# A change to a kernel

A Trainium2 kernel in raw Bass. Each change is traced through the code before it is run; then its result is given, and at the end why.

## The inputs

From the reference program:

~~~python
D_MODEL = 2048
BATCH = 1
SEQ = 256
DEPTH = 2
N_HEADS = 32
HEAD_DIM = 64
SWA_KV_HEADS = 4
SWA_WINDOW = 128
Q_BLOCK = 128
NSA_KV_HEADS = 4
CMP_LEN = 32
CMP_STRIDE = 16
CMP_HIDDEN = 512
SEL_LEN = 64
SEL_TOPK = 16
NSA_WINDOW = 512
D_FF = 5632
CONV_WIDTH = 3
RMS_EPS = 1e-6
MASK_VALUE = -1e30
FORCE_VALUE = 1e30
N_MIXERS = 2
N_SWA_LAYERS = (DEPTH + 1) // 2
N_NSA_LAYERS = DEPTH // 2
SWA_IN = N_HEADS * HEAD_DIM + 2 * SWA_KV_HEADS * HEAD_DIM
NSA_IN = N_HEADS * HEAD_DIM + 6 * NSA_KV_HEADS * HEAD_DIM + 3 * N_HEADS
F32 = jnp.float32
kernel_name = 'hybrid_swa_sink_nsa_convffn'
_drawn_inputs = setup_inputs
def setup_inputs(seed: int = 0) -> dict:
    key = jax.random.key(seed)
    ks = iter(jax.random.split(key, 32))
    def rnd(shape, scale):
        return jax.random.normal(next(ks), shape, jnp.float32) * scale
    HD = N_HEADS * HEAD_DIM
    return {
        'x': rnd((BATCH, SEQ, D_MODEL), 1.0),
        'norm_g': 1.0 + rnd((DEPTH, 4, D_MODEL), 0.02),
        'swa_w_in': rnd((N_SWA_LAYERS, D_MODEL, SWA_IN), D_MODEL ** -0.5),
        'swa_b_in': rnd((N_SWA_LAYERS, SWA_IN), 0.02),
        'swa_sinks': rnd((N_SWA_LAYERS, N_HEADS), 0.5),
        'swa_w_o': rnd((N_SWA_LAYERS, HD, D_MODEL), HD ** -0.5),
        'swa_b_o': rnd((N_SWA_LAYERS, D_MODEL), 0.02),
        'nsa_w_in': rnd((N_NSA_LAYERS, D_MODEL, NSA_IN), D_MODEL ** -0.5),
        'nsa_cmp_pe': rnd((N_NSA_LAYERS, 2, CMP_LEN, HEAD_DIM), 0.1),
        'nsa_cmp_w1': rnd((N_NSA_LAYERS, 2, CMP_LEN * HEAD_DIM, CMP_HIDDEN), (CMP_LEN * HEAD_DIM) ** -0.5),
        'nsa_cmp_b1': rnd((N_NSA_LAYERS, 2, CMP_HIDDEN), 0.02),
        'nsa_cmp_w2': rnd((N_NSA_LAYERS, 2, CMP_HIDDEN, HEAD_DIM), CMP_HIDDEN ** -0.5),
        'nsa_cmp_b2': rnd((N_NSA_LAYERS, 2, HEAD_DIM), 0.02),
        'nsa_w_o': rnd((N_NSA_LAYERS, HD, D_MODEL), HD ** -0.5),
        'ffn_w_gate': rnd((DEPTH, D_MODEL, D_FF), D_MODEL ** -0.5),
        'ffn_w_up': rnd((DEPTH, D_MODEL, D_FF), D_MODEL ** -0.5),
        'ffn_conv_w': rnd((DEPTH, CONV_WIDTH, D_FF), CONV_WIDTH ** -0.5),
        'ffn_conv_b': rnd((DEPTH, D_FF), 0.02),
        'ffn_w_down': rnd((DEPTH, D_FF, D_MODEL), D_FF ** -0.5),
    }
def setup_inputs(seed=0):
    import zlib
    import numpy as np
    out = dict(_drawn_inputs(seed))
    spreads = {}
    factors = {'nsa_cmp_b1': 6.862, 'nsa_cmp_b2': 4.131, 'ffn_conv_b': 3.557}
    for name, (base, spread) in spreads.items():
        noise = np.random.default_rng([zlib.crc32(name.encode()), seed]).standard_normal(out[name].shape)
        drawn = base * np.exp(spread * noise) if base else spread * noise
        out[name] = jnp.asarray(drawn.astype(out[name].dtype))
    for name, factor in factors.items():
        out[name] = (out[name] * factor).astype(out[name].dtype)
    return out
~~~

## The kernel

This version passes the check below. Parts that the changes do not touch are left out, as marked.

~~~python
from contextlib import ExitStack
import numpy as np
import concourse.bass as bass
from concourse import mybir
F32 = mybir.dt.float32
F32R = mybir.dt.float32r
ALU = mybir.AluOpType
ACT = mybir.ActivationFunctionType
P = 128
S = 256
D = 2048
F = 5632
HD = 64
NH = 32
GROUPS = 4
HPG = NH // GROUPS
KT = D // P
FT = F // P
UNIT = 512
UT = UNIT // P
NF = F // UNIT
CK = 2
# ... lines 23 to 36 left out
KV0, Q0, O0, FF0, DN0 = 0, 1, 5, 9, 31
KC1, KS1, KW1, WK1, WV1, Q1, O1, FF1, DN1 = 35, 36, 37, 38, 39, 40, 44, 48, 70
UNITS = 74
MIXED = [(KS1, c) for c in range(4)] + [(u, c + d) for c in range(4) for u, d in ((KS1, 4), (WK1, 0))]
# ... lines 41 to 47 stand in the diff
FIRST_SLOT = 3
COMPRESSED, COMPRESSED_TURNED = -1, -2
LAST_SLOT = 47
PAIR_ORDER = [(0, c) for c in range(5)] + [(1, 0), (0, 5)] + [(1, c) for c in range(1, 6)] + [(0, 6), (0, 7), (1, 6), (1, 7)]
PARTS = [(0, 0), (0, 1), (1, 0), (1, 1)]
HELD = 3
# ... lines 54 to 59 stand in the diff
def first_chunk(u):
    longer = min(max(u - DN0, 0), 4) + min(max(u - DN1, 0), 4)
    return CH * u + (CHF - CH) * longer
CHUNKS = first_chunk(UNITS)
# ... lines 64 to 68 left out
def end_of(u):
    return first_chunk(u) + 14 if u in (O0, O1) else first_chunk(u + 1)
# ... lines 71 to 131 left out
def build_program(nc, x, gains, stream, b_in, b_o, sinks, conv, pe, b1, w2, b2k, b2v, w_gates, out):
    with ExitStack() as ctx:
# ... lines 134 to 137 left out
        sets = [ctx.enter_context(nc.psum_tensor(f"set{i}", [P, UT, 512], F32)) for i in range(2)]
# ... lines 139 to 141 left out
        norm_banks = [sets[0], sets[1], sets[0], sets[1], sets[1]]
# ... lines 143 to 177 left out
        with ExitStack() as c:
            hs = sb("hs", [KT, 2 * S], F32R, c)
# ... lines 180 to 256 left out
        hi_ready, lo_ready, chunk_used = sem("hi_ready"), sem("lo_ready"), sem("chunk_used")
        raw_first, hi_first, lo_first = sem("raw_first"), sem("hi_first"), sem("lo_first")
        h_hi_first, h_first = sem("h_hi_first"), sem("h_first")
        half_ready, evacuated = sem("half_ready"), sem("evacuated")
# ... lines 261 to 269 left out
        x_ready, x_turned, h_hi_ready, h_ready = sem("x_ready"), sem("x_turned"), sem("h_hi_ready"), sem("h_ready")
# ... lines 271 to 278 left out
        total_ready, recip_ready, probs_ready = sem("total_ready"), sem("recip_ready"), sem("probs_ready")
# ... lines 280 to 299 left out
        out_ready, out_done = sem("out_ready"), sem("out_done")
# ... lines 301 to 303 left out
        N_CONST = 9
        def items_before(layer, g=0):
            return (0 if layer == 0 else GROUPS * HPG) + g * len(attention_items(layer))
# ... lines 307 to 316 stand in the diff
            return c + 1 if n == 0 else CH + (CH - CK) * (n - 1) + c - CK + 1
        def x_count(n, c):
            return (CH - CK) * (n - 1) + c - CK + 1
        def group_pair(layer, m):
            return divmod(m, len(attention_pairs(layer)))
        def pair_heads(layer, m):
            return attention_pairs(layer)[group_pair(layer, m)[1]]
        def pair_item(layer, m):
            return attention_items(layer)[pair_heads(layer, m)[0]]
        def item(layer, m, h):
            g, n = group_pair(layer, m)
# ... lines 328 to 330 left out
        def scaled_item(layer, m, h):
            g, n = group_pair(layer, m)
            return item(layer, m, h) if layer == 0 else item(layer, m, h) - (g + 1)
# ... lines 334 to 345 left out
        def set_of(u):
            if u in (KV0, KC1):
# ... lines 348 to 350 left out
            base = next(b for b in (DN1, FF1, O1, DN0, FF0, O0) if u >= b)
# ... lines 352 to 359 left out
        def _(sp):
# ... lines 361 to 405 left out
            for n, (t, b) in enumerate(OUT_PARTS):
                if (t, b) == (1, 2):
                    sp.wait_ge(last_copied, 1)
                else:
                    sp.wait_ge(out_ready, n + 1 - (n == 7))
# ... lines 411 to 414 left out
        def _(pool):
# ... lines 416 to 483 left out
            def stack_pair(g, p):
                pool.wait_ge(turned_low, g + 1)
                if g > 0:
                    pool.wait_ge(o_ready, items_through(1, block_pairs(4 * (g - 1) + p)[1]))
                own = slice(p * PAIR_ROWS, (p + 1) * PAIR_ROWS)
                for k, part in enumerate((0, 1, 0)):
                    nc.gpsimd.tensor_copy(stack_c[k * PAIR_ROWS:(k + 1) * PAIR_ROWS, p, :],
                                          turned_c[own, part, :]).then_inc(stacked, 1)
                    pool.wait_ge(stacked, 3 * (UT * g + p) + k + 1)
            for layer in range(2):
                if layer == 1:
                    pool.wait_ge(chunk_used, first_chunk(KC1))
                    nc.gpsimd.memset(blocks[0][:, :, :, GROUPS * NC:HD].bitcast(F32), 0.0).then_inc(pads_ready, 1)
# ... lines 497 to 502 stand in the diff
                    pool.wait_ge(vc_rep_ready, 1)
                    mask_values()
                def normalize(m):
                    i, kind = pair_item(layer, m)
                    g = group_pair(layer, m)[0]
# ... lines 508 to 513 left out
                    for h, s in enumerate(pair_heads(layer, m)):
                        i, kind = attention_items(layer)[s]
                        if kind == "swa":
# ... lines 517 to 520 left out
                            nc.gpsimd.tensor_scalar(e[:, P:S], e[:, P:S], recip[:, n, h, 1:2], 1.0, ALU.mult,
                                                    ALU.mult).then_inc(probs_ready, 1)
# ... lines 523 to 528 left out
                        ins.then_inc(probs_ready, 1)
# ... lines 530 to 535 left out
                def next_bias(m):
                    g = group_pair(layer, m)[0]
                    if g == GROUPS - 1:
                        return
                    for h, s in enumerate(pair_heads(layer, m)):
                        i, kind = attention_items(layer)[s]
                        if kind == "sel":
                            continue
                        pool.wait_ge(scores_read, item(layer, m, h) + 1)
                        pool.sem_inc(passed_pool, 1)
# ... lines 546 to 560 stand in the diff
                ff = FF0 if layer == 0 else FF1
                pool.wait_ge(chunk_used, first_chunk(ff))
                nc.gpsimd.tensor_copy(cw[:].rearrange("p a b -> p (a b)"), conv_sb[:, layer, 0, :]).then_inc(cw_ready, 1)
# ... lines 564 to 568 left out
        def _(pe):
            mm = nc.tensor.matmul
            def chunk(c, last_c, g, slot, u, rhs, width, kt0, at, tile_before=None, spread=0):
                w = width
                for j in range(CK):
                    first, final = c == 0 and j == 0, c == last_c and j == CK - 1
                    r = rhs(kt0 + j)
                    def high(t):
                        cols = slice(j * UNIT + t * P, j * UNIT + (t + 1) * P)
                        return mm(sets[set_of(u)][:, t, 0:2 * w], whi[:, slot, cols], r, start=first, stop=final)
# ... lines 579 to 585 stand in the diff
                        for t in range(UT):
                            high(t)
                        pe.wait_ge(*((lo_first, 1) if c == 0 else (lo_ready, g + 1)))
                        for t in range(UT):
# ... lines 590 to 594 left out
                    for t in range(UT + 1):
                        if t < UT:
                            if tile_before and t % CK == 0:
                                tile_before(c * UT + j * CK + t // CK)
                            if c == 0 and j == 0 and at is not None:
                                pe.wait_ge(evacuated, at + t)
# ... lines 601 to 604 left out
                        if final:
                            if t < UT:
                                low(t)
                            if t > 0:
                                last = high(t - 1)
                        else:
                            if t < UT:
                                high(t)
                            if t > 0:
                                last = low(t - 1)
                last.then_inc(chunk_used, 1)
# ... lines 616 to 628 left out
            def token_chunk(u, k, source, c, g, tile_before=None):
# ... lines 630 to 634 left out
                for m, (j, t, i) in enumerate(turns):
# ... lines 636 to 639 left out
                    if kt == 0 and i == 0:
                        pe.wait_ge(evacuated, UT * (u if u == O1 else u - 1))
# ... lines 642 to 650 left out
                ins.then_inc(chunk_used, 1)
# ... lines 652 to 663 left out
            def last_tile(t, b, c):
                pe.wait_ge(last_x, c + 1 if t == 0 else CH + c - CK * SUMMED_BANKS + 1)
# ... lines 666 to 670 left out
            def last_bank(t, b):
                for c in (CK * b, CK * b + 1):
                    last_tile(t, b, c)
            def between_last(t, c, j):
                if (t, c, j) == (1, -1, 0):
                    last_bank(0, 0)
                if (t, c, j) == (1, -1, 1):
                    last_bank(0, 1)
            def last_chunks(u, k, source, n, between):
                for t in range(TT):
                    for c in range(n - HELD, n):
# ... lines 682 to 696 left out
                        if t == 1:
                            ins.then_inc(chunk_used, 1)
# ... lines 699 to 705 left out
            def turn_x(n, c):
# ... lines 707 to 710 left out
                else:
                    pe.wait_ge(x_ready, x_count(n, c))
                for kt in range(CK):
                    for t in range(TT):
                        if n == 0:
                            o = norm_banks[n][:, c % X_BANKS, t * S + kt * P:t * S + (kt + 1) * P]
                            src = xT[:, c * CK + kt, t * P:(t + 1) * P]
                        else:
                            o = norm_banks[n][:, turn_bank(c), kt * S + t * P:kt * S + (t + 1) * P]
                            src = x_sb[:, c, t, kt * P:(kt + 1) * P]
                        ins = nc.tensor.transpose(o, src, ident[:])
                ins.then_inc(x_turned, 1)
            def turn_part(n, c, t):
                pe.wait_ge(x_part, 4 * (n - 1) + CK * t + c + 1)
                for kt in range(CK):
                    ins = nc.tensor.transpose(turned_part(n, c, kt, t), x_sb[:, c, t, kt * P:(kt + 1) * P],
                                              ident[:])
                ins.then_inc(x_part_turned, 1)
            def between_norm(n):
                def between(t, c, j):
                    if (t, c, j) == (1, -1, 0):
                        turn_part(n, 0, 0)
                    if (t, c, j) == (1, -1, 1 if n == 1 else 0):
                        turn_part(n, 1, 0)
# ... lines 735 to 745 left out
            def first_chunks(n, u):
# ... lines 747 to 752 left out
                def high(c, j, tile, t):
                    return mm(tokens(sets[set_of(u)][:, tile, :], t), whi[:, (g + c) % RING, cols(j, tile)],
                              tokens(hs[:, CK * c + j, :], t), start=(c, j, t) == (0, 0, 0), stop=False)
                def high_both(c, j, tile):
                    return mm(sets[set_of(u)][:, tile, :], whi[:, (g + c) % RING, cols(j, tile)], hs[:, CK * c + j, :],
                              start=False, stop=False)
                def low(c, j, tile):
                    return mm(sets[set_of(u)][:, tile, S:2 * S], wlo[:, (g + c) % RING, cols(j, tile)], hs[:, CK * c + j, 0:S],
                              start=False, stop=False)
                def first_tokens(tiles):
                    for c, j in early:
                        pe.wait_ge(h_part, part_count(n, c, j, 0))
                        pe.wait_ge(hi_ready, g + c + 1)
                        for tile in tiles:
                            if (c, j) == (0, 0) and set_of(u) == 0 and tile != 1:
                                pe.wait_ge(evacuated, UT * (u - 1) + (CK * (tile - 1) if tile else 0))
                            high(c, j, tile, 0)
                first_tokens((0, 1, 2))
# ... lines 771 to 784 stand in the diff
                        last = low(0, j, tile)
                last.then_inc(chunk_used, 1)
                turn_x(n, CK)
                for j in range(CK):
                    pe.wait_ge(h_part, part_count(n, 1, j, 1))
                    for tile in range(UT):
                        if (1, j) in early:
                            high(1, j, tile, 1)
# ... lines 793 to 798 left out
                last.then_inc(chunk_used, 1)
# ... lines 800 to 802 left out
            def spread_r(n):
                if n == 0:
                    pe.wait_ge(post_in, 32)
                    nc.tensor.transpose(norm_banks[0][0:5 * KT, UT - 1, S:S + P], post_sb[:].rearrange("p a b -> p (a b)"),
                                        ident[:])
                pe.wait_ge(diag_ready, n + 1)
                mm(norm_banks[n][:, UT - 1, 0:S], ones[:], diag[:].rearrange("p a b -> p (a b)"), start=True,
                   stop=True).then_inc(r_spread, 1)
            def q_chunk(u, c, g, banks, tile_before=None):
                slot = g % RING
                for j in range(CK):
                    kt = CK * c + j
                    r = hs[:, kt, :]
# ... lines 816 to 819 left out
                    for n, (t, i) in enumerate(turns):
                        if tile_before and n % 6 == 0:
                            tile_before(c * UT + j * CK + n // 6)
                        if kt == 0 and n == 0:
                            if u in (Q0 + 1, KW1):
                                pe.wait_ge(rnorm_ready, 1 if u < KW1 else 3)
                            if u in (Q0 + 2, Q0 + 3):
                                pe.wait_ge(evacuated, UT * (u - 1))
                            if u in (Q1, Q1 + 1):
                                pe.wait_ge(evacuated, UT * ((KW1 if u == Q1 else KS1) + 1))
                        if kt == 0 and n in (0, 6) and u in (Q1 + 2, Q1 + 3):
                            pe.wait_ge(evacuated, UT * (u - 1) + (2 if n == 0 else 4))
# ... lines 832 to 839 left out
                ins.then_inc(chunk_used, 1)
# ... lines 841 to 847 left out
            def attention(layer, host):
# ... lines 849 to 854 left out
                def scores(m, n):
                    i, kind = pair_item(layer, m)
                    g = group_pair(layer, m)[0]
# ... lines 858 to 863 left out
                    if kind == "cmp":
                        for p in range(HPG // 2):
                            pe.wait_ge(evacuated, UT * (q0 + g) + p + 1)
# ... lines 867 to 870 left out
                    if kind == "swa":
                        pe.wait_ge(evacuated, UT * (q0 + g) + i // 2 + 1)
# ... lines 873 to 884 left out
                def turn(m, h):
# ... lines 886 to 888 left out
                    if pair_item(layer, m)[1] == "cmp":
                        pe.wait_ge(cmp_probs, group_pair(layer, m)[0] + 1)
# ... lines 891 to 893 left out
                    else:
                        pe.wait_ge(probs_ready, scaled_item(layer, m, h) + 1)
# ... lines 896 to 900 left out
                def outputs(m, n):
                    i, kind = pair_item(layer, m)
                    g = group_pair(layer, m)[0]
# ... lines 904 to 937 left out
                def blocks_before(tile):
                    for b, k in scoring[tile]:
# ... lines 940 to 943 left out
                        if b < BLOCKS and k in (0, 2):
                            pairs = block_pairs(b)
                            last_group = group_pair(layer, pairs[0])[0] == GROUPS - 1
# ... lines 947 to 965 left out
            def compress_chunk(u, c, g):
                n = u - WK1
                if c == 0:
                    pe.wait_ge(block_ready, n + 1)
                    pe.wait_ge(pads_ready, n + 1)
                    pe.wait_ge(evacuated, UT * (KC1 + 1))
# ... lines 972 to 978 left out
                ins.then_inc(chunk_used, 1)
# ... lines 980 to 986 left out
            def gate_products(c):
                o = sets[1][0:96, 1, :]
                if c == 0:
                    pe.wait_ge(wg_ready, 1)
                    pe.wait_ge(evacuated, UT * (KC1 + 1))
                for kt in (CK * c, CK * c + 1):
                    mm(o, wg_split[:, kt, 0, :], hs[:, kt, :], start=kt == 0, stop=False)
                    ins = mm(o[:, S:2 * S], wg_split[:, kt, 1, :], hs[:, kt, 0:S], start=False, stop=kt == KT - 1)
# ... lines 995 to 1051 left out
            for layer in range(2):
                q0, o0, ff, dn = ((Q0, O0, FF0, DN0), (Q1, O1, FF1, DN1))[layer]
                n = 2 * layer
                if layer == 0:
# ... lines 1056 to 1059 left out
                    unit(KV0, hs, waits=h_waits(n))
                else:
                    first_chunks(n, KC1)
                    unit(KC1, hs, waits=h_waits(n), done=CK)
# ... lines 1064 to 1081 left out
                unit(ff, hs, waits=h_waits(n), done=CK)
                spread_r(n)
                unit(ff + 1, hs, spread=n)
                with pe.Fori(0, NF - 1) as f:
                    for u in (ff + 2, ff + 3):
                        unit(u, hs, lp=(f, 2 * CH, 2 * UT))
                def hid_waits(c):
                    if c % 2 == 0 and c // 2 >= NF - 2:
                        pe.wait_ge(hid_ready, NF * layer + c // 2 + 1)
                    elif c == 0:
                        pe.wait_ge(hid_ready, NF * layer + NF - 2)
                for k in range(4):
# ... lines 1094 to 1112 stand in the diff
            def split(g0, more=0, turn=0):
                slot = g0 % RING
                act.wait_ge(raw_in[slot], turn + 16 * (g0 // RING + 1))
                if g0 >= RING:
                    act.wait_ge(chunk_used, more + (g0 - RING + 1))
                A(whi[:, slot, :], raw[:, slot, :], ACT.Copy).then_inc(hi_ready, 1)
            def loop_terms(lp):
                return (lp[0] * lp[1], lp[0] * (lp[1] // RING * 16), lp[0] * lp[2]) if lp else (0, 0, 0)
            def unit_first_half(u, lp=None, bias_of=None, scale=1.0, width=S, by_tile=False):
                more, _, more_e = loop_terms(lp)
                act.wait_ge(chunk_used, more + (first_chunk(u) + CH))
                st = set_of(u)
                if bias_of is None:
                    if scale == 1.0 and not by_tile:
                        A(half[:, st, :, 0:width], sets[st][:, :, 0:width], ACT.Copy).then_inc(half_ready, UT)
                    else:
                        for t in range(UT):
                            A(half[:, st, t, :], sets[st][:, t, 0:S], ACT.Copy, scale=scale).then_inc(half_ready, 1)
                else:
                    for t in range(UT):
                        A(half[:, st, t, :], sets[st][:, t, 0:S], ACT.Identity, bias=bias_of(t),
# ... lines 1134 to 1146 left out
            def load_sqrt():
                A(spare[:], eps[:], ACT.Sqrt)
            def take_root(k):
                act.wait_ge(total_sq, k + 1)
                A(root[:], sq_total[:], ACT.Sqrt, bias=eps[:], scale=1.0 / D).then_inc(root_ready, 1)
            def square_x(n, q):
                if n > 0 and q == 0:
                    act.wait_ge(x_part, 4 * n)
                elif n > 0:
                    act.wait_ge(x_ready, x_count(n, CK * q + 1))
                else:
                    act.wait_ge(x_copied, CK * (q + 1))
                for t in range(TT):
                    if q > 0:
                        act.wait_ge(x_squared, 8 * n + 2 * (q - 1) + t + 1)
                    elif n > 0:
                        act.wait_ge(y_squared, 8 * n - 1 + t)
                    A(unread[:, t, :].rearrange("p (a f) -> p a f", a=CK), x_sb[:, q * CK:(q + 1) * CK, t, :], ACT.Square,
                      accum_out=sq_x[:, t, q:q + 1]).then_inc(x_squared, 1)
            def high_of_part(n, gain, c, kt, t):
                k = CK * c + kt
                if kt == 0:
                    act.wait_ge(x_part_turned, 4 * (n - 1) + CK * t + c + 1)
                A(hs[:, k, t * P:(t + 1) * P], turned_part(n, c, kt, t), ACT.Copy,
                  scale=g_sb[:, gain, k:k + 1]).then_inc(h_hi_part, 1)
            def high_of_h(n, gain, c):
                act.wait_ge(x_turned, rest_count(n, c))
                for kt in range(CK):
                    ins = A(hs[:, c * CK + kt, 0:S], norm_banks[n][:, turn_bank(c), kt * S:(kt + 1) * S], ACT.Copy,
                            scale=g_sb[:, gain, c * CK + kt:c * CK + kt + 1])
                ins.then_inc(h_hi_ready, 1)
            def high_of_x(c):
                act.wait_ge(x_in[c], 16)
                for kt in range(CK):
                    k = c * CK + kt
                    ins = A(hs[:, k, 0:S], xT[:, k, :], ACT.Copy, scale=g_sb[:, 0, k:k + 1])
# ... lines 1183 to 1185 left out
            def bias_kv(which):
                act.wait_ge(summed, which + 1)
                t = (k_raw, v_raw)[which]
                for f in range(2):
                    b = 16 + 2 * which + f
                    A(t[:, 0, f, :], t[:, 0, f, :], ACT.Identity, bias=b_in_sb[:, b:b + 1]).then_inc(kv_biased, 1)
            def split_first():
                for j in range(CK):
                    act.wait_ge((raw_first, raw_in[0])[j], 16)
                    A(whi[:, 0, j * UNIT:(j + 1) * UNIT], raw[:, 0, j * UNIT:(j + 1) * UNIT],
                      ACT.Copy).then_inc((hi_first, hi_ready)[j], 1)
            def first_norm():
# ... lines 1198 to 1201 left out
                for c in range(CH):
# ... lines 1203 to 1207 left out
                    if c in (4, 6):
                        square_x(0, c // 2 - 2)
                split(first_chunk(Q0))
                square_x(0, 2)
                split(first_chunk(Q0) + 1)
                square_x(0, 3)
                take_root(0)
                split(first_chunk(Q0) + 2)
                unit_first_half(KV0)
# ... lines 1217 to 1221 left out
            def prenorm(n, gain, u):
                g0 = first_chunk(u)
                split(g0 + 1)
                for c, kt in PARTS[:3]:
                    high_of_part(n, gain, c, kt, 0)
                if n > 1:
                    high_of_part(n, gain, 1, 1, 0)
                y_evac(u - 1, n - 1, 3, (1,))()
                if n == 1:
                    act.wait_ge(h_part, part_count(n, 1, 0, 0))
                    high_of_part(n, gain, 1, 1, 0)
                for c, kt in PARTS:
                    high_of_part(n, gain, c, kt, 1)
                split(g0 + 2)
                for c in range(CK, CH):
# ... lines 1237 to 1246 stand in the diff
                    for t in tiles:
                        act.wait_ge(y_first if t == 0 else chunk_used, 4 * n + k + 1 if t == 0 else end_of(u))
                        src = sets[0][:, CK * (k % 2) + t, :]
                        if biased:
                            act.wait_ge(evacuated, UT * u + CK * (t + 1))
# ... lines 1252 to 1257 left out
                        A(dst, src, ACT.Square, accum_out=sq_y[:, t, k:k + 1]).then_inc(y_squared, 1)
                        if k == 3:
                            act.wait_ge(y_squared, 8 * n + 7 + t)
                            act.wait_ge(y_part_ready, n + 1)
                            A(root[:, t:t + 1], sq_y[:, t, 3:4], ACT.Sqrt, bias=y_part[:, t:t + 1],
                              scale=1.0 / D).then_inc(y_root, 1)
                return evac
            def attention(layer, host):
# ... lines 1266 to 1269 left out
                def copy_turned(m, h):
                    act.wait_ge(probs_turned, item(layer, m, h) + 1)
                    if pair_item(layer, m)[1] == "cmp":
                        if m > 0:
                            act.wait_ge(stacked, 3 * UT * group_pair(layer, m)[0])
                        A(scored_c[:], ps_turned[:, 0:S], ACT.Copy)
                        A(turned_c[:, 0, :], ps_turned[:, 0:S], ACT.Copy).then_inc(turned_copied, 1)
# ... lines 1277 to 1283 left out
                    A(turned[:, n, h, 0:wide], ps_turned[:, 0:wide], ACT.Copy).then_inc(turned_copied, 1)
                def copy_scores(m):
                    g = group_pair(layer, m)[0]
# ... lines 1287 to 1289 left out
                    A(scored_c[:], ps_scores[0][1][:, 0:S], ACT.Copy).then_inc(cmp_copied, 1)
                def exponents(m, h):
                    g, n = group_pair(layer, m)
                    i, kind = attention_items(layer)[attention_pairs(layer)[n][h]]
                    if kind == "cmp":
                        act.wait_ge(cmp_step, g * 6 + 3)
                        A(probs_c[:], probs_c[:], ACT.Exp, scale=-1.0).then_inc(exp_ready, 1)
# ... lines 1297 to 1300 left out
                    for t in range(TT):
                        cols = slice(ends[t], ends[t + 1])
                        ins = A(probs[:, pair_block % 2, b, h, cols], scored[:, b, h, cols], ACT.Exp, bias=neg_max[:, b, h, t:t + 1],
                                scale=-1.0, accum_out=sums[:, b, h, t:t + 1])
                    if kind == "swa":
                        ins = A(sink_e[:, b, h, :], neg_max[:, b, h, :], ACT.Exp,
                                bias=sinks_sb[:, g * HPG + i:g * HPG + i + 1])
                    ins.then_inc(exp_ready, 1)
                def pair_high(m):
                    g = group_pair(layer, m)[0]
                    p = pair_item(layer, m)[0] // 2
                    act.wait_ge(o_ready, items_through(layer, m))
                    A(os_[:, g * 4 + p, 0:S], ps_o[:, 0:S], ACT.Copy).then_inc(o_hi_ready, 1)
                def twin_high(m):
                    act.wait_ge(o_ready, items_through(layer, m + 1))
                    A(os_[:, m:m + 2, 0:S], ps_o[:].rearrange("p (a s) -> p a s", a=2), ACT.Copy).then_inc(o_hi_ready, 2)
# ... lines 1317 to 1359 left out
            for layer in range(2):
                q0, o0, ff, dn = ((Q0, O0, FF0, DN0), (Q1, O1, FF1, DN1))[layer]
# ... lines 1362 to 1372 left out
                def block_high(n):
                    act.wait_ge(block_built, n + 1)
                    A(blocks[n][:, :, 0, 0:GROUPS * NC], block_f[:], ACT.Copy).then_inc(block_hi, 1)
                def gate_weights_high():
                    act.wait_ge(late_in, 64)
                    A(wg_split[:, :, 0, :], wg_raw[:], ACT.Copy).then_inc(wg_hi, 1)
                def copy_z(n):
                    act.wait_ge(chunk_used, used_up(WK1 + n))
# ... lines 1381 to 1384 left out
                    A(z_sb[:], sets[1][:, 3 * n, :], ACT.Copy).then_inc(z_ready, 1)
                def copy_gates():
                    act.wait_ge(gate_dot, 1)
                    A(gate_t[0:96, :], sets[1][0:96, 1, 0:S], ACT.Copy).then_inc(gate_half, 1)
# ... lines 1389 to 1396 left out
                def copy_values():
                    for w in range(2):
                        act.wait_ge(v_turned, 2 + w)
                        A(v_nat[:, w].rearrange("p a b -> p (a b)"), sets[1][:, 1 - w, :], ACT.Copy).then_inc(v_ready, 1)
                def after_values():
                    if layer == 0:
                        act.wait_ge(v_turned, 1)
                        A(v_nat[:, 0].rearrange("p a b -> p (a b)"), sets[1][:, 0, :], ACT.Copy).then_inc(v_ready, 1)
# ... lines 1405 to 1417 left out
                    A(vc_all[0:GROUPS * NC, :], ps_o[0:GROUPS * NC, 0:HD], ACT.Copy).then_inc(vc_ready, 1)
                def q_bias(u):
                    if layer == 1:
                        return
                    for t in range(UT):
                        act.wait_ge(prepared, 2)
                        act.wait_ge(q_scaled, UT * (u - Q0) + t + 1)
                        A(qg[:, t, :], qg[:, t, :], ACT.Identity,
                          bias=b_q[:, UT * (u - Q0) + t:UT * (u - Q0) + t + 1]).then_inc(evacuated, 1)
                def copy_repeated():
                    act.wait_ge(vc_rep_done, 1)
                    A(vc_rep[:, 0, :], sets[1][:, 0, 0:GROUPS * HD], ACT.Copy).then_inc(vc_rep_hi, 1)
# ... lines 1430 to 1465 left out
                act.wait_ge(chunk_used, first_chunk(o0))
# ... lines 1467 to 1475 left out
                def ffn_pair(ff, lp, f, first=False):
# ... lines 1477 to 1482 left out
                    A(gate[:], gate[:], ACT.Silu).then_inc(gate_ready, 1)
# ... lines 1484 to 1488 left out
                    A(hid[:, bass.ds(f * UT, UT), 0:S], gate[:], ACT.Copy).then_inc(hid_hi, 1)
# ... lines 1490 to 1492 left out
                act.wait_ge(chunk_used, first_chunk(dn))
# ... lines 1494 to 1497 left out
            def copy_out(t, b, turned):
                act.wait_ge(out_turned, turned)
                A(out_f[:, 4 * b:4 * b + 4, t * P:(t + 1) * P], out_bank(t, b).rearrange("p (a s) -> p a s", s=P),
                  ACT.Copy).then_inc(out_ready, 1)
# ... lines 1502 to 1509 left out
        def _(dve):
            V = nc.vector
            def split(g0, more=0):
                slot = g0 % RING
                dve.wait_ge(hi_ready, more + (g0 + 1))
                V.tensor_tensor(wlo[:, slot, :], raw[:, slot, :], whi[:, slot, :].bitcast(F32),
                                ALU.subtract).then_inc(lo_ready, 1)
# ... lines 1517 to 1530 left out
            def add_halves(u, dst, lp=None, scale=None, width=S):
                _, more_e = loop_terms(lp)
                st = set_of(u)
                for t in range(UT):
# ... lines 1535 to 1540 left out
                    ins.then_inc(evacuated, 1)
# ... lines 1542 to 1559 left out
            def low_of_part(n, gain, c, kt, t):
                k = CK * c + kt
                dve.wait_ge(h_hi_part, part_count(n, c, kt if (n, c, t) == (1, 1, 0) or (c, t) == (0, 1) else 1, t))
                V.scalar_tensor_tensor(hs[:, k, S + t * P:S + (t + 1) * P], turned_part(n, c, kt, t),
                                       g_sb[:, gain, k:k + 1], hs[:, k, t * P:(t + 1) * P].bitcast(F32),
                                       ALU.mult, ALU.subtract).then_inc(h_part, 1)
            def low_of_h(n, gain, c):
                dve.wait_ge(h_hi_ready, rest_count(n, c))
                for kt in range(CK):
                    k = c * CK + kt
                    ins = V.scalar_tensor_tensor(hs[:, k, S:2 * S], norm_banks[n][:, turn_bank(c), kt * S:(kt + 1) * S],
                                                 g_sb[:, gain, k:k + 1], hs[:, k, 0:S].bitcast(F32),
                                                 ALU.mult, ALU.subtract)
                ins.then_inc(h_ready, 1)
            def make_diag():
                for t in range(TT):
                    ins = V.tensor_scalar(diag[:, t, :], ident[:], r_token[:, t:t + 1], None, ALU.mult)
                ins.then_inc(diag_ready, 1)
            def low_of_x(c):
                for kt in range(CK):
                    k = c * CK + kt
                    dve.wait_ge(*((h_hi_first, 1) if k == 0 else (h_hi_ready, c + 1)))
                    ins = V.scalar_tensor_tensor(hs[:, k, S:2 * S], xT[:, k, :], g_sb[:, 0, k:k + 1],
                                                 hs[:, k, 0:S].bitcast(F32), ALU.mult, ALU.subtract)
# ... lines 1584 to 1586 left out
            def copy_x(c):
                dve.wait_ge(x_turned, c + 1)
                V.tensor_copy(x_sb[:, c].rearrange("p t f -> p (t f)"), norm_banks[0][:, c % X_BANKS, :]).then_inc(x_copied, 1)
# ... lines 1590 to 1595 left out
            def first_norm():
# ... lines 1597 to 1612 left out
                add_halves(KV0, lambda t: (k_raw if t < 2 else v_raw)[:, 0, t % 2, :])
                split(first_chunk(Q0) + RING - 1)
            def after_q0_split(c):
                if c == RING:
                    spread_to_rnorm(0)
                if c == RING + 1:
                    times_r(KV0, k_raw[:, 0], 1)
                if c == RING + 2:
                    times_r(KV0, v_raw[:, 0], 2)
# ... lines 1622 to 1633 left out
            def bias_y(u, n, k, t):
                bias_row = bo_rows[:, k * UNIT:(k + 1) * UNIT].rearrange("p (a f) -> p a f", a=CK)
                dve.wait_ge(y_first if t == 0 else chunk_used, 4 * n + k + 1 if t == 0 else end_of(u))
                V.tensor_tensor(y[:, CK * k:CK * (k + 1), t, :],
                                sets[0][:, CK * (k % 2) + t, :].rearrange("p (a f) -> p a f", a=CK), bias_row,
                                ALU.add).then_inc(evacuated, CK)
            def scale_y(u, n, k, t):
                cols = slice(k * UNIT, (k + 1) * UNIT)
                gain = gain_rows[:, cols].rearrange("p (a f) -> p a f", a=CK)
                part = y[:, CK * k:CK * (k + 1), t, :]
                dve.wait_ge(y_squared, 8 * n + 2 * k + t + 1)
                if O0 <= u < O0 + 4:
                    V.tensor_tensor(part, part, gain, ALU.mult).then_inc(y_scaled, 1)
                    return
                V.tensor_tensor(part, sets[0][:, CK * (k % 2) + t, :].rearrange("p (a f) -> p a f", a=CK), gain,
                                ALU.mult).then_inc(evacuated, CK)
            def y_evac(u, n, k):
                def evac():
# ... lines 1652 to 1660 left out
                    for t in range(TT if k < 3 else 1):
                        scale_y(u, n, k, t)
# ... lines 1663 to 1665 left out
            def add_y(lo, hi, done, by, tiles=(0, 1)):
                for t in tiles:
                    ins = V.scalar_tensor_tensor(x_sb[:, lo:hi, t, :], y[:, lo:hi, t, :], r_token[:, t:t + 1],
                                                 x_sb[:, lo:hi, t, :], ALU.mult, ALU.add)
                if done is not None:
                    ins.then_inc(done, by)
            def last_norm(n, u_last):
# ... lines 1673 to 1677 left out
                    add_last(c, 0)
                scale_y(u_last, n, 3, 0)
                dve.wait_ge(evacuated, UT * u_last + CK)
                for c in range(6, CH):
# ... lines 1682 to 1690 stand in the diff
            def norms(n, u_last, gain, u):
                g0 = first_chunk(u)
                biased = n == 0
                if biased:
                    bias_y(u_last, n, 3, 0)
                    dve.wait_ge(y_scaled, 6)
                else:
                    dve.wait_ge(evacuated, UT * u_last)
                inverse_of_y(n, 0)
                for c in range(CK):
                    add_y(c, c + 1, x_part, 1, (0,))
                scale_y(u_last, n, 3, 0)
                add_y(2, 4, None, 0, (0,))
                for c, kt in PARTS[:2]:
                    low_of_part(n + 1, gain, c, kt, 0)
                if biased:
# ... lines 1707 to 1735 stand in the diff
                low_of_h(n + 1, gain, 5)
                split(g0 + 5)
# ... lines 1738 to 1748 stand in the diff
                    V.tensor_copy(post_rows[0:5 * KT, :], norm_banks[0][0:5 * KT, UT - 1, S:S + P]).then_inc(rows_turned, 1)
                V.tensor_copy(rnorm[:], norm_banks[n][:, UT - 1, 0:S]).then_inc(rnorm_ready, 1)
                dve.wait_ge(rnorm_ready, n + 1)
            def times_r(u, t, k):
                dve.wait_ge(evacuated, UT * (u + 1))
                V.tensor_tensor(t, t, row_of_r(t.shape[1]), ALU.mult).then_inc(summed, 1)
                dve.wait_ge(summed, k)
            def attention(layer, host):
# ... lines 1757 to 1760 left out
                def add_bias(m, h):
                    g, n = group_pair(layer, m)
# ... lines 1763 to 1789 left out
                def reciprocals(m):
                    g = group_pair(layer, m)[0]
# ... lines 1792 to 1807 left out
                    if layer == 1 and pair_block > 0:
                        dve.wait_ge(probs_ready, scaled_item(layer, block_pairs(pair_block - 1)[b], -1) + 1)
                    if layer == 0 and m >= 2:
                        dve.wait_ge(probs_ready, scaled_item(layer, m - 2, -1) + 1)
# ... lines 1812 to 1822 left out
                def pair_low(m):
                    g = group_pair(layer, m)[0]
# ... lines 1825 to 1902 left out
            for layer in range(2):
# ... lines 1904 to 1921 left out
                def read_kv(n):
                    dve.wait_ge(chunk_used, used_up((KS1, KW1)[n]))
                    for k, t in enumerate((k_raw, v_raw)):
                        V.tensor_tensor(t[:, n], sets[0][:, 2 * n + k, :].rearrange("p (f s) -> p f s", f=2), row_of_r(2),
                                        ALU.mult).then_inc(evacuated, 2)
                    dve.wait_ge(evacuated, UT * ((KS1, KW1)[n] + 1))
# ... lines 1928 to 1942 left out
                def q_evac(u, halves=(0, 1)):
                    g = u - q0
                    for half_unit in halves:
                        if half_unit == 0:
                            dve.wait_ge(q_first, GROUPS * layer + g + 1)
                        else:
                            dve.wait_ge(chunk_used, first_chunk(u) + CH)
# ... lines 1950 to 1953 left out
                        V.scalar_tensor_tensor(qg[:, 2 * half_unit:2 * half_unit + 2, :],
                                               bank.rearrange("p (t s) -> p t s", t=2), -HD ** -0.5, row_of_r(2),
                                               ALU.mult, ALU.mult).then_inc(evacuated if layer == 1 else q_scaled, 2)
                def mixed_splits():
                    for n in range(RING, len(MIXED) + RING):
                        if n == len(MIXED) + RING - 1:
                            q_evac(q0)
                        if n == freed_by(KW1):
                            read_kv(1)
                            dve.sem_inc(evacuated, 2 * UT)
# ... lines 1964 to 1994 left out
                def ffn_pair(ff, lp, f, first=False):
# ... lines 1996 to 2005 left out
                    dve.wait_ge(evacuated, more_e + UT * (ff + 1))
# ... lines 2007 to 2027 left out
                    dve.wait_ge(evacuated, more_e + UT * (ff + 2))
# ... lines 2029 to 2056 left out
    for layer in range(2):
# ... lines 2058 to 2092 left out
~~~

## The check

Each version is built for the chip and then run in the instruction-level simulator with its race detector on. The run must end, and the outputs must be finite and agree with the reference within bounds. A version can fail by a data race, a semaphore race, a deadlock, NaN or inf, wrong values, a read of memory that it has not written, or a refusal by the build. The simulator fills memory that was never written with NaN and refuses most reads of bytes that still belong to an earlier tile.

## Change 1, to the kernel above

~~~diff
--- before.py
+++ after.py
@@ -41,7 +41,7 @@
 MIXED += [(u, c + d) for c in range(4) for u, d in ((KW1, 0), (WK1, 4))]
 MIXED += [v for c in range(4) for v in ((KW1, c + 4), (WV1, 2 * c), (WV1, 2 * c + 1))]
 MIXED += [(Q1, c) for c in range(8)]
-SUMMED_BANKS = 3
+SUMMED_BANKS = 1
 X_BANKS = 3
 BLOCKS = 16
 LAG = 2
@@ -54,6 +54,8 @@
 PAIR_ROWS = 2 * NP
 STACK_ROWS = 3 * PAIR_ROWS
 STACK_AFTER = {3: (0,), 5: (1,), 7: (2, 3)}
+LAST_STACK_BEFORE = {3: (0,), 5: (1,), 7: (2,)}
+LAST_STACK_AFTER = {7: (3,)}
 BLOCK_SPLITS = (8, 10, 12, 14)
 FIRST_PRODUCTS = 10
 OUT_PARTS = [(0, 0), (0, 1), (0, 2), (0, 3), (1, 0), (1, 1), (1, 2), (1, 3)]
@@ -307,10 +309,10 @@
         def bias_before(layer):
             return 0 if layer == 0 else HPG + 3 * HPG
         def turned_part(n, c, kt, t):
-            b = c if t == 0 or c == 1 else (2, 0)[kt]
+            b = c if t == 0 else (2, 0)[kt] if c == 0 else 3 if n == 1 else 1
             return norm_banks[n][:, b, t * S + kt * P:t * S + (kt + 1) * P]
         def turn_bank(c):
-            return 3 if c == CK else (c + 1) % CK
+            return 2 if c == CK else (c + 1) % CK
         def part_count(n, c, kt, t):
             return 8 * (n - 1) + 4 * t + CK * c + kt + 1
         def rest_count(n, c):
@@ -497,6 +499,8 @@
                     nc.gpsimd.memset(blocks[1][:, :, :, GROUPS * NC:HD].bitcast(F32), 0.0).then_inc(pads_ready, 1)
                 else:
                     pool.wait_ge(chunk_used, 2)
+                if layer == 1:
+                    pool.wait_ge(chunk_used, end_of(KC1))
                 bias_tables(layer)
                 if layer == 1:
                     pool.wait_ge(gates_ready, 1)
@@ -546,15 +550,21 @@
                         t = bias_c[:].rearrange("p a b n -> p (a b n)") if kind == "cmp" else bias[:, i, :]
                         nc.gpsimd.tensor_scalar(t, t, 0.25, 1.0, ALU.mult, ALU.mult).then_inc(bias_ready, 1)
                 for m in range(PAIRS[layer]):
+                    g, r = group_pair(layer, m)
+                    last_group = layer == 1 and g == GROUPS - 1
+                    if last_group and r in LAST_STACK_BEFORE:
+                        pool.wait_ge(probs_ready, scaled_item(layer, m - 1, -1) + 1)
+                        for p in LAST_STACK_BEFORE[r]:
+                            stack_pair(g, p)
                     normalize(m)
                     next_bias(m)
                     if layer == 0 and m > 0:
                         mask_turned(m - 1)
                     if layer == 1:
-                        g, r = group_pair(layer, m)
-                        if r in STACK_AFTER:
+                        after = LAST_STACK_AFTER if last_group else STACK_AFTER
+                        if r in after:
                             pool.wait_ge(probs_ready, scaled_item(layer, m, -1) + 1)
-                        for p in STACK_AFTER.get(r, ()):
+                        for p in after.get(r, ()):
                             stack_pair(g, p)
                 if layer == 0:
                     mask_turned(PAIRS[0] - 1)
@@ -579,7 +589,7 @@
                     def low(t):
                         cols = slice(j * UNIT + t * P, j * UNIT + (t + 1) * P)
                         return mm(sets[set_of(u)][:, t, w:2 * w], wlo[:, slot, cols], r[:, 0:w], start=False, stop=False)
-                    if u == KV0 and j == 0 and c < last_c:
+                    if (u == KV0 and j == 0 and c < last_c) or (u in (FF0, KC1, FF1) and j == 0 and c in (2, 3)):
                         if c == 0:
                             pe.wait_ge(h_first, 1)
                         pe.wait_ge(*((hi_first, 1) if c == 0 else (hi_ready, g + 1)))
@@ -771,14 +781,15 @@
                 if n < 3:
                     first_tokens((3,))
                 turn_part(n, 0, 1)
+                turn_part(n, 1, 1)
                 for j in range(CK):
                     pe.wait_ge(h_part, part_count(n, 0, j, 1))
-                    for tile in range(UT):
-                        if n == 3 and (j, tile) == (0, 3):
-                            first_tokens((3,))
+                    for tile in range(UT if n < 3 else UT - 1):
                         high(0, j, tile, 1)
-                    if j == 0:
-                        turn_part(n, 1, 1)
+                if n == 3:
+                    first_tokens((3,))
+                    for j in range(CK):
+                        high(0, j, 3, 1)
                 pe.wait_ge(lo_ready, g + 1)
                 for j in range(CK):
                     for tile in range(UT):
@@ -1094,19 +1105,19 @@
                     token_unit(dn + k, k, hid, hid_waits if k == 0 else None,
                                None if k < 3 else between_last if layer else between_norm(n + 1))
             last_bank(0, 2)
+            last_bank(0, 3)
             for b in range(SUMMED_BANKS):
-                if b == 2:
-                    pe.wait_ge(out_ready, 1)
                 for n, (c, f, at) in enumerate(bank_tiles(b)):
                     mm(out_bank(1, b)[:, at], x_sb[:, c, 1, f], ident[:], start=n == 0, stop=False)
-            last_bank(0, 3)
             pe.wait_ge(diag_part, 1)
             for b in range(SUMMED_BANKS):
                 for n, (c, f, at) in enumerate(bank_tiles(b)):
                     ins = mm(out_bank(1, b)[:, at], y[:, c, 1, f], diag[:, 1, :], start=False, stop=n == 2 * CK - 1)
                 ins.then_inc(out_turned, 1)
-            pe.wait_ge(out_ready, 2)
-            last_bank(1, 3)
+            for b in range(SUMMED_BANKS, 4):
+                if b > 1:
+                    pe.wait_ge(out_ready, b - 1)
+                last_bank(1, b)
         @block.scalar
         def _(act):
             A = nc.scalar.activation
@@ -1237,10 +1248,9 @@
                     high_of_h(n, gain, c)
                     if c <= 6:
                         split(g0 + c + 1)
-                    if c <= 5:
-                        square_x(n, c - 2)
-                    if c == 6:
-                        take_root(n)
+                    if 3 <= c <= 6:
+                        square_x(n, c - 3)
+                take_root(n)
             def y_evac(u, n, k, tiles=(0, 1)):
                 biased = O0 <= u < O0 + 4
                 def evac():
@@ -1682,9 +1692,10 @@
                     add_last(c, 0)
                 inverse_of_y(n, 1)
                 V.tensor_scalar(diag[:, 1, :], ident[:], r_token[:, 1:2], None, ALU.mult).then_inc(diag_part, 1)
-                scale_y(u_last, n, 3, 1)
-                dve.wait_ge(evacuated, UT * (u_last + 1))
                 for c in range(CK * SUMMED_BANKS, CH):
+                    if c == 6:
+                        scale_y(u_last, n, 3, 1)
+                        dve.wait_ge(evacuated, UT * (u_last + 1))
                     add_last(c, 1)
                 dve.wait_ge(out_turned, 7)
                 V.tensor_copy(out_f[:, 8:12, P:2 * P], out_bank(1, 2).rearrange("p (a s) -> p a s", s=P)).then_inc(last_copied, 1)
@@ -1707,29 +1718,30 @@
                     bias_y(u_last, n, 3, 1)
                 for c, kt in PARTS[2:3] if biased else PARTS[2:]:
                     low_of_part(n + 1, gain, c, kt, 0)
+                add_y(4, 6, None, 0, (0,))
                 inverse_of_y(n, 1)
                 for c in range(CK):
                     add_y(c, c + 1, x_part, 1, (1,))
                 if biased:
                     low_of_part(n + 1, gain, 1, 1, 0)
-                scale_y(u_last, n, 3, 1)
                 for c, kt in PARTS[:2]:
                     low_of_part(n + 1, gain, c, kt, 1)
                 add_y(2, 3, x_ready, 1, (1,))
+                scale_y(u_last, n, 3, 1)
                 for c, kt in PARTS[2:]:
                     low_of_part(n + 1, gain, c, kt, 1)
                 split(g0 + 1)
-                low_of_h(n + 1, gain, 2)
                 if biased:
                     dve.wait_ge(y_scaled, 8)
                 else:
                     dve.wait_ge(evacuated, UT * (u_last + 1))
                 add_y(3, 4, x_ready, 1, (1,))
+                low_of_h(n + 1, gain, 2)
                 split(g0 + 2)
+                add_y(4, 5, x_ready, 1, (1,))
                 low_of_h(n + 1, gain, 3)
-                add_y(4, 5, x_ready, 1)
                 split(g0 + 3)
-                add_y(5, 6, x_ready, 1)
+                add_y(5, 6, x_ready, 1, (1,))
                 low_of_h(n + 1, gain, 4)
                 split(g0 + 4)
                 add_y(6, 7, x_ready, 1)
@@ -1738,11 +1750,11 @@
                 add_y(7, 8, x_ready, 1)
                 low_of_h(n + 1, gain, 6)
                 split(g0 + 6)
+                split(g0 + 7)
+                low_of_h(n + 1, gain, 7)
                 token_sum(sq_x, x_squared, 8 * (n + 2))
-                split(g0 + 7)
                 token_inverse(n + 1)
                 make_diag()
-                low_of_h(n + 1, gain, 7)
             def spread_to_rnorm(n):
                 dve.wait_ge(r_spread, n + 1)
                 if n == 0:
~~~

### Trace

1. Hunks in order.
 - `SUMMED_BANKS` 3 to 1.
 - New tables `LAST_STACK_BEFORE` and `LAST_STACK_AFTER`.
 - `turned_part`: bank for (c=1, t=1) becomes 3 when n==1, else 1. `turn_bank(2)` goes from 3 to 2.
 - Pool: extra `chunk_used` wait before `bias_tables(1)`, and last-group stacking order.
 - PE `chunk`: all-high-then-all-low form for FF0, KC1, FF1 at j=0, c in (2,3).
 - PE `first_chunks`: `turn_part(n,1,1)` moved up, tile 3 for n=3 moved down.
 - PE tail: banks 1 to 3 of tokens 1 through `last_bank`; out_ready waits redistributed.
 - ACT `prenorm`: squares one step later, `take_root` after the loop.
 - DVE `last_norm`: `scale_y(...,3,1)` delayed to c==6.
 - DVE `norms`: adds, `scale_y`, `low_of_h`, splits and `token_sum` reordered.

2. Tail counts on out_turned. Old order: (0,0),(0,1),(0,2) make 3, `last_bank(0,3)` makes 4, summed banks 5, 6, 7, `last_bank(1,3)` 8, if the summed loops run b=0..2. New: (0,2),(0,3) make 3 and 4, summed bank (1,0) 5, (1,1) 6, (1,2) 7, (1,3) 8. The unchanged `dve.wait_ge(out_turned, 7)` still names bank (1,2).

3. Tail waits on last_x. `CH + c - CK * SUMMED_BANKS + 1` gives 9 for c=2 and 14 for c=7. DVE runs `add_last(c, 1)` for c=2..7, six steps after the eight for t=0, so 9..14 match. The summed loop reads x_sb and y only at c=0,1, which are never added for t=1.

4. Tail bank reuse. Old waits: out_ready 1 before (1,2), out_ready 2 before (1,3). New loop: b=1 none, b=2 waits 1, b=3 waits 2. The same wait guards each. `last_bank(0,3)` loses the incidental out_ready 1 that preceded it. Does it share a bank with (0,0)? `out_bank` is left out; (1,2) is the one paired with (0,0) by the waits. Its last_x 7 and 8 still follow the evacuated wait for token tile 0. Nothing printed shows a conflict.

5. DVE tail: can `add_last(2..5, 1)` run before `scale_y(...,3,1)`? They read y columns 2..5, written by k=1 and k=2. The earlier `dve.wait_ge(evacuated, UT * u_last + CK)` covers those, and c=6 follows `evacuated >= UT * (u_last + 1)`. r_token column 1 was already read by the diag instruction in the passing order straight after `inverse_of_y`; the inner wait of that function is not printed.

6. `turned_part` and the early `turn_part(n,1,1)`. For n=2,3 the transpose writes bank 1, where (c=1, t=0) was read by ACT and DVE. The Trainium skill's PSUM page makes any two engines on one bank and quadrant a collision, disjoint columns included. The former order had h_part at `part_count(n,0,0,1)` = 8(n-1)+5 in front, above all four t=0 parts. Now the `first_tokens` waits precede it, over `early`, whose definition is left out. The test `if (1, j) in early` and the n=1 branches show that (1,1) is the part that arrives late at n=1: DVE does `low_of_part(n+1, gain, 1, 1, 0)` after the tile-1 adds only when biased. At n=1 the new bank is 3, untouched by t=0. For n=2,3 DVE does `PARTS[2:]` before them, consistent with `early` holding all four and waiting to 8(n-1)+4. That closes the hazard as far as the print allows.

7. Bank 3 at n=1 is sets[1]; it formerly took `turn_x(1,2)`, which now goes to bank 2. Later r is spread into bank 3, after unit(ff), when h is complete. At n=2 bank 3 of sets[0] still holds y for t=1; nothing new writes it, and moving c=2 to bank 2 relieves it.

8. `turn_x(n,2)` overwrites bank 2, which holds only (c=0, kt=0, t=1). PE has waited h_part for (0,0,1) and (0,1,1), and DVE's low follows ACT's high through h_hi_part. Ordered. `turn_x(n,3)` in bank 0 keeps its old place; bank 1 for c=4 comes after the waits `part_count(n,1,j,1)`.

9. ACT against DVE on the parts: for (c=1,t=1) DVE waits kt=1 of h_hi_part, so both highs are finished before the low reads that bank. At (1,1,0) for n=1, ACT waits h_part of (1,0,0). No collision with bank 3.

10. n=3 cycle check. PE does tiles 0..2, both turn_parts, waits h_part (0,0,1) and (0,1,1), then tile 3 waits `UT*(u-1)+4`. DVE does lows (0,0,1),(0,1,1), `add_y(2,3)`, then `scale_y(...,3,1)`, which gives that count. Leaving tile 3 at its old place would have needed scale_y before (0,1,1); the move matches. For n=1 tile 3 needs evacuated raised by `bias_y(...,3,1)`, issued early. For n=2 set_of is 1 and no such wait exists. In the new tile 3 group `first_tokens` issues `start=True` first, then t=1 products with bits clear; legal on one queue.

11. x_ready counts: c=2..7 give 1..6 per norm. The t=0 half of c=4,5 is added in `add_y(4, 6, None, 0, (0,))`, before the t=1 adds that signal. Its y source k=2 is covered by y_scaled 6 or evacuated UT*u_last. No column is added twice: `add_y(4,5)` and `add_y(5,6)` are now `(1,)` only.

12. Norm cycle: ACT at c=6 squares q=3 and waits x_count(n,7), produced by `add_y(7,8)`, which DVE issues after `low_of_h(5)`. ACT `high_of_h(7)` then precedes `take_root`; DVE `low_of_h(7)` precedes `token_sum`. Split g0+7 follows ACT's split at c=6. No loop.

13. `chunk` at c=2,3: hi_ready g+1, four highs, lo_ready g+1, four lows; j=1 uses the old path and sets `last`. Each tile's bank still takes its high and then its low, so the accumulation order in it does not change. The lines after the lows are left out, but KV0 runs them at every c below last. DVE's split(g0+2) after low_of_h(2) needs ACT's split only.

14. Pool: `end_of(KC1)` is first_chunk(36). PE must finish KC1 without the bias; pads_ready precedes this wait, and KC1 uses hs only. Last group, r=3: `stack_pair(3,0)` precedes normalize(r=3). It needs turned_low 4, o_ready of group 2 and own probs_ready of r=2. Could turned_low need normalize(r=3)? The cmp pair is turned on cmp_probs, and DVE's printed probs_ready waits reach back one pair block. The place where turned_low is raised is left out; no cycle is shown. Pairs p=0,1,2,3 are each stacked once, in order, so `3 * (UT * g + p) + k + 1` holds.

15. Weighing: every changed count, bank and order closes or matches its partner. The riskiest new access is the early transpose into bank 1 for n=2,3, closed by `pe.wait_ge(h_part, part_count(n, c, j, 0))` over `early`. Next is Pool's earlier turned_low wait, where a deadlock would appear if anywhere. The forecast is a pass.

Verdict before the run: it passes the check (chance of passing: 79 in 100).

### Result

The version passed the check. It also gave the right result on a Trainium2 chip.

## Why change 1 passed

A near version failed with a data race:

~~~text
PsumBankConflict: PSUM bank conflict (core 0): PE WRITE(set0) and the earlier DVE READ(set0) both use PSUM bank 3, partitions 0-31, and nothing orders them: the earlier instruction is DVE instruction #910 and engine PE is only synchronized with DVE instructions through #909.
Prior Instruction I-13397 : DVE TensorTensor out=[dt.float32@y_set+3328:[[4096, 128], [512, 2], [1, 256]]] in=[dt.float32@set0_set+1536:[[2048, 128], [1, 512]], dt.float32@gain_rows_set+1536:[[2048, 128], [1, 512]]] op=AluOpType.mult  update:S[evacuated]+=2
[cut]
~~~

From that version to this one:

~~~diff
--- before.py
+++ after.py
@@ -312,6 +312,6 @@
             b = c if t == 0 else (2, 0)[kt] if c == 0 else 3 if n == 1 else 1
             return norm_banks[n][:, b, t * S + kt * P:t * S + (kt + 1) * P]
-        def turn_bank(n, c):
-            return 3 if c == CK and n > 1 else 1 if c == CK else (c + 1) % CK
+        def turn_bank(c):
+            return 2 if c == CK else (c + 1) % CK
         def part_count(n, c, kt, t):
             return 8 * (n - 1) + 4 * t + CK * c + kt + 1
@@ -727,5 +727,5 @@
                             src = xT[:, c * CK + kt, t * P:(t + 1) * P]
                         else:
-                            o = norm_banks[n][:, turn_bank(n, c), kt * S + t * P:kt * S + (t + 1) * P]
+                            o = norm_banks[n][:, turn_bank(c), kt * S + t * P:kt * S + (t + 1) * P]
                             src = x_sb[:, c, t, kt * P:(kt + 1) * P]
                         ins = nc.tensor.transpose(o, src, ident[:])
@@ -1184,5 +1184,5 @@
                 act.wait_ge(x_turned, rest_count(n, c))
                 for kt in range(CK):
-                    ins = A(hs[:, c * CK + kt, 0:S], norm_banks[n][:, turn_bank(n, c), kt * S:(kt + 1) * S], ACT.Copy,
+                    ins = A(hs[:, c * CK + kt, 0:S], norm_banks[n][:, turn_bank(c), kt * S:(kt + 1) * S], ACT.Copy,
                             scale=g_sb[:, gain, c * CK + kt:c * CK + kt + 1])
                 ins.then_inc(h_hi_ready, 1)
@@ -1578,5 +1578,5 @@
                 for kt in range(CK):
                     k = c * CK + kt
-                    ins = V.scalar_tensor_tensor(hs[:, k, S:2 * S], norm_banks[n][:, turn_bank(n, c), kt * S:(kt + 1) * S],
+                    ins = V.scalar_tensor_tensor(hs[:, k, S:2 * S], norm_banks[n][:, turn_bank(c), kt * S:(kt + 1) * S],
                                                  g_sb[:, gain, k:k + 1], hs[:, k, 0:S].bitcast(F32),
                                                  ALU.mult, ALU.subtract)
~~~

The fragile place is the order of `scale_y(u_last, n, 3, 1)` and the transpose of c=2 in the norm with n=2. That `scale_y` reads `sets[0][:, CK * (k % 2) + t, :]`, bank 3, and `norm_banks[2]` is also `sets[0]`. The change moves it behind `add_y(2, 3, x_ready, 1, (1,))`. `turn_x(2, 2)` waits only for `x_ready` at `x_count(2, 2)` = 7, which that add supplies, so the wait no longer covers the read of bank 3. `return 2 if c == CK else (c + 1) % CK` sends the transpose to bank 2. The `scale_y` of token tile 0 read that bank before any x_part of t=1, and PE waits for the part it held through `part_count(n, 0, j, 1)`.

The near version kept bank 3 for n > 1. Its message names the DVE read `set0_set+1536` with `y_set+3328`, which is c=6, t=1, and PE synchronized only through #909, likely the add just in front. The message names no PE instruction, but the versions differ in `turn_bank` alone, and PE uses it only in `turn_x`, where c=2 with n=2 is the one case that put bank 3 of `sets[0]` in its reach: the writer is `turn_x(2, 2)`. Before the change the same bank was safe because `scale_y` stood in front of the signalling add.

The rule is the message's; the Trainium skill's PSUM page likewise makes two engines on one bank and quadrant a collision.

The trace in hindsight. The forecast was right. Step 7 came nearest: it saw y for t=1 in bank 3 of `sets[0]` and that c=2 had left it, but did not tie this to the moved `scale_y`. Step 15 then named another access, bank 1, as the riskiest. Step 10 is false where it says the old place of tile 3 "would have needed scale_y before (0,1,1)": `turn_part(n, 0, 1)` is already issued, so DVE can finish that low, add and scale while PE waits, and PE is merely held up. Steps 2, 4, 5, 6, 13 and 14 lean on left-out lines (the end of `last_tile`, `out_bank`, `inverse_of_y`, `early`, the lines after the lows in `chunk`, where turned_low is raised). The pass settles the open doubts of steps 4, 6 and 14 for this version.

To carry over. When a PSUM read is moved behind the increment that another engine waits for, check every later write to that bank that relied on that wait, for each norm whose `norm_banks` entry is the same set.
